# A change to a kernel

A Trainium2 kernel in Tile. Each change is traced through the code before it is run; then its result is given, and at the end why.

## The inputs

From the reference program:

~~~python
D_MODEL = 1024
BATCH = 1
SEQ = 256
DEPTH = 2
N_MIXERS = 2
RMS_EPS = 1e-6
FFN_HIDDEN = 2816
Q_BLOCK = 128
NEG = -1e30
MLA_HEADS = 16
MLA_Q_LORA = 384
MLA_KV_LORA = 256
MLA_NOPE = 64
MLA_ROPE = 32
MLA_V = 64
ROPE_THETA = 10000.0
NSA_HEADS = 16
NSA_GROUPS = 4
NSA_QK = 64
NSA_V = 64
CMP_BLOCK = 32
CMP_STRIDE = 16
CMP_HIDDEN = 128
SEL_BLOCK = 64
SEL_TOP_N = 16
WINDOW = 512
SEL_Q_CHUNK = 16
REL_BUCKETS = 32
REL_MAX_DIST = 128
DEPTH_2 = 1
MEM_LEN = 256
DA_HEADS = 8
DA_HEAD_DIM = 64
DA_QK = DA_HEADS * 2 * DA_HEAD_DIM
DA_V = DA_HEADS * 2 * DA_HEAD_DIM
SSD_EXPAND = 2
SSD_INNER = SSD_EXPAND * D_MODEL
SSD_HEAD_DIM = 64
SSD_HEADS = SSD_INNER // SSD_HEAD_DIM
SSD_GROUPS = 4
SSD_HEADS_PER_GROUP = SSD_HEADS // SSD_GROUPS
SSD_STATE = 128
SSD_CONV = 4
SSD_CHUNK = 128
SSD_CONV_DIM = SSD_INNER + 2 * SSD_GROUPS * SSD_STATE
XA_HEADS = 4
XA_HEAD_DIM = D_MODEL // XA_HEADS
D_FF = 2816
N_BRANCH = 2
NORM_EPS = 1e-6
SUBLN_EPS = 1e-5
_drawn_inputs = setup_inputs
def setup_inputs(seed=0):
    out = dict(first_inputs(seed))
    for name, value in second_inputs(seed + 1).items():
        if name != "x":
            out[name + "_2"] = value
    return out
def setup_inputs(seed=0):
    import zlib
    import numpy as np
    out = dict(_drawn_inputs(seed))
    spreads = {}
    factors = {'ffn_norm_a': 6.445,
     'mix_norm': 7.461,
     'ffn_norm_b': 7.504,
     'final_norm': 4.202,
     'mla_q_norm': 8.0,
     'mla_kv_norm': 8.0,
     'nsa_cmp_pos_k': 8.0,
     'ffn1_pre_g_2': 3.624,
     'ffn1_post_g_2': 5.114,
     'mix_pre_g_2': 2.88,
     'mix_post_g_2': 3.973,
     'b_gate_2': 8.0,
     'da_lambda_q1_2': 5.272,
     'da_lambda_k1_2': 8.0,
     'da_subln_g_2': 6.957,
     'ssd_conv_b_2': 3.891,
     'ssd_norm_g_2': 5.429,
     'xa_pre_g_2': 5.122,
     'xa_post_g_2': 20.623,
     'mem_norm_g_2': 3.28,
     'ffn2_pre_g_2': 31.783,
     'ffn2_post_g_2': 50.424,
     'nsa_cmp_pos_v': 4.361,
     'ssd_D_2': 8.0}
    for name, (base, spread) in spreads.items():
        noise = np.random.default_rng([zlib.crc32(name.encode()), seed]).standard_normal(out[name].shape)
        drawn = base * np.exp(spread * noise) if base else spread * noise
        out[name] = __import__('jax').numpy.asarray(drawn.astype(out[name].dtype))
    for name, factor in factors.items():
        out[name] = (out[name] * factor).astype(out[name].dtype)
    return out
~~~

## The kernel

This version passes the check below. Parts that the changes do not touch are left out, as marked.

~~~python
import contextlib
import math
from collections import deque
import numpy as np
import concourse.bass as bass
import concourse.tile as tile
from concourse import mybir
from concourse.masks import make_identity
F32 = mybir.dt.float32
F32R = mybir.dt.float32r
BF16 = mybir.dt.bfloat16
AF = mybir.ActivationFunctionType
# ... lines 13 to 16 left out
P = 128
D = 1024
# ... lines 19 to 24 stand in the diff
    def __getattr__(self, n):
        return self
# ... lines 27 to 34 left out
class Chunk:
    def __init__(self, stream, idx, hi, lo):
        self.stream, self.idx, self.hi, self.lo = stream, idx, hi, lo
# ... lines 38 to 44 stand in the diff
        self.loaded = self.split = self.next = self.oldest = 0
        self.freed = set()
        self.staged, self.ready = {}, {}
    def _load(self):
        k, j = self.k, self.loaded
        name, layer, k0, nk, c0, n = self.plan[j]
# ... lines 51 to 53 left out
        st = k.p_st.tile([P, self.SIZE], F32, name=f"st{j}", tag="st")
# ... lines 55 to 62 left out
        _, _, _, nk, _, n = self.plan[j]
        st = self.staged.pop(j)
        hi = k.p_hi.tile([P, self.SIZE], F32R, name=f"hi{j}", tag="hi")
        lo = k.p_lo.tile([P, self.SIZE], F32R, name=f"lo{j}", tag="lo")
# ... lines 67 to 74 left out
    def advance(self):
        if self.plan is None:
            return
        limit = min(self.oldest + self.BUFS, len(self.plan))
        while self.split < limit:
            self._split()
        while self.loaded < min(self.split + self.STAGE, len(self.plan)):
            self._load()
    def get(self, key):
        j = self.next
        self.next += 1
        if self.plan is None:
            self.order.append(key)
            return Chunk(self, j, Null(), Null())
        assert self.plan[j] == key, (self.plan[j], key)
        if self.split <= j:
            assert j < self.oldest + self.BUFS, "the weight buffers are all in use"
            while self.split <= j:
                self._split()
        hi, lo = self.ready.pop(j)
        return Chunk(self, j, hi, lo)
# ... lines 96 to 100 left out
class XT:
    _n = 0
    def __init__(self, hi, lo):
# ... lines 104 to 109 stand in the diff
        self.ws = Stream(self, plan)
        self.queue = deque()
# ... lines 112 to 116 left out
    def t(self, pool, shape, tag, dt=F32, bufs=None):
        return pool.tile(shape, dt, name=self.name(tag), tag=tag, bufs=bufs)
    def bank(self, tag, shape=(P, 512), dt=F32):
        pool = {"mm": self.ps_mm, "tp": self.ps_tp, "ac": self.ps_ac}[tag]
        return pool.tile(list(shape), dt, name=self.name(tag), tag=tag)
    def small(self, n=1):
        return self.p_s.tile([P, 16], F32, name=self.name("s"), tag="s")[:, :n]
    def defer(self, items, key, fn):
        self.queue.append([items + 1, key, fn])
# ... lines 126 to 130 left out
    def require(self, key):
        while any(e[1] == key for e in self.queue):
            self.queue.popleft()[2]()
# ... lines 134 to 147 left out
    def new_xt(self, pool, kt, tag, bufs=None):
        hi = self.t(pool, [P, kt, S], tag + "h", F32R, bufs)
        lo = self.t(pool, [P, kt, S], tag + "l", F32R, bufs)
        return XT(hi, lo)
    def transpose_into(self, src, kt, xt, tt, k0=0):
        nc = self.nc
        cols = slice(tt * P, tt * P + P)
        for a in range(0, kt, 4):
            n = min(4, kt - a)
            ps = self.bank("tp", (P, 4, P))
            for j in range(n):
                nc.tensor.transpose(ps[:, j], src[:, (a + j) * P : (a + j + 1) * P], self.ident)
            self.split_evac(xt, slice(k0 + a, k0 + a + n), cols, ps[:, :n])
    def rstd(self, ssq, n, eps, w=1):
        t = self.small(w)
        self.nc.gpsimd.tensor_scalar(t, ssq, 1.0 / n, eps, ALU.mult, ALU.add)
# ... lines 164 to 186 stand in the diff
        tail = min(tail, len(flat) - head)
        items = []
        for part in (flat[:head], *[[f] for f in flat[head : len(flat) - tail]], flat[len(flat) - tail :]):
            items += [(f, 0) for f in part] + [(f, 1) for f in part]
        chunks, psums = {}, {}
        for (b, c), tt in items:
            self.require((xt.id, tt))
            key = blocks[b][c]
            _, _, k0, nk, _, n = key
            if (b, c) not in chunks:
                chunks[b, c] = self.ws.get(key)
            ch = chunks[b, c]
            kk = sum(x[3] for x in blocks[b][:c])
            ktot = sum(x[3] for x in blocks[b])
            segs = [(a, min(n - a, 512)) for a in range(0, n, 512)]
            if (b, tt) not in psums:
                psums[b, tt] = [self.bank("mm") for _ in segs]
            ps = psums[b, tt]
            cols = slice(tt * P, tt * P + P)
            for k in range(nk):
                first, last = kk + k == 0, kk + k == ktot - 1
                xh, xl = xt.hi[:, k0 + k, cols], xt.lo[:, k0 + k, cols]
                for i, (a, w) in enumerate(segs):
                    nc.tensor.matmul(ps[i][:, :w], xh, ch.hi[:, k, a : a + w], start=first, stop=False)
                    nc.tensor.matmul(ps[i][:, :w], xh, ch.lo[:, k, a : a + w], start=False, stop=False)
                for i, (a, w) in enumerate(segs):
                    nc.tensor.matmul(ps[i][:, :w], xl, ch.hi[:, k, a : a + w], start=False, stop=last)
            if tt == 1:
# ... lines 215 to 245 stand in the diff
        with self.pool("ffn", 1) as pf, self.pool("ffn2", 2) as pf2:
            ht = self.new_xt(pf, FF // P, "ht")
            blocks, widths = [], []
# ... lines 249 to 294 stand in the diff
            kw["side"] = side
        return self.tc.tile_pool(name=self.name(name), bufs=bufs, **kw)
    def run(self, gen):
        for _ in gen:
            pass
    def both(self, main, back, ratio=1):
# ... lines 301 to 312 left out
        for _ in back:
            pass
    def mla(self, xt, pa, pb, finish):
        nc = self.nc
        cqT, ckvT = self.new_xt(pa, 3, "cq"), self.new_xt(pa, 2, "ckv")
        gq, gkv = self.t(pa, [P, 384], "gq"), self.t(pa, [P, 256], "gkv")
# ... lines 319 to 323 left out
        scale = 96 ** -0.5
        def rope(out, x, tt, h, kind):
            cos, sin = self.cos[:, kind, tt], self.sin[:, kind, tt]
            a = self.t(pb, [P, 4, 2, 16], "ra")
            b = self.t(pb, [P, 4, 2, 16], "rb")
            if not isinstance(cos, Null):
                cos = cos[:, None, None, :].to_broadcast([P, h, 2, 16])
                sin = sin[:, None, :].to_broadcast([P, h, 16])
            nc.vector.tensor_mul(a[:, :h], x, cos)
            nc.vector.tensor_mul(b[:, :h, 0], x[:, :, 1], sin)
            nc.vector.tensor_mul(b[:, :h, 1], x[:, :, 0], sin)
# ... lines 335 to 352 stand in the diff
                hs = slice(8 * b + 4 * i, 8 * b + 4 * i + 4)
                nc.scalar.activation(k[tt][:, hs, 0:64], x[:, :, 0:64], AF.Copy)
                nc.vector.tensor_copy(v[tt][:, hs], x[:, :, 64:128])
        def ev_q(b, tt, ps):
            x = ps[0][:, :384].rearrange("p (h c) -> p h c", h=4)
# ... lines 358 to 365 stand in the diff
        def qk(h):
            ps = self.bank("tp", (P, 4, P))
            for i, s in enumerate((q[0], q[1], k[0], k[1])):
                nc.tensor.transpose(ps[:96, i], s[:, h], self.ident)
            t = self.t(pb, [96, 4, P], "qkT")
            self.copy(t, ps[:96])
# ... lines 372 to 378 stand in the diff
            nc.tensor.matmul(ps[:, 128:384], self.identb, self.maskb, start=False, stop=True)
            st[h] = self.softmax(pb, ps, sums[:, 0, h : h + 1], sums[:, 1, h : h + 1])
        acc = {}
        def pv(h):
            pT = st.pop(h)
# ... lines 384 to 396 left out
        yield from self.pipe(16, [qk, scores, lambda h: st.__setitem__(h, self.p_transpose(pb, st.pop(h))), pv])
        oT = self.new_xt(self.p_xt, 8, "xt")
# ... lines 399 to 405 stand in the diff
        return ap.unsqueeze(len(shape) - 1).to_broadcast(shape)
    def pipe(self, n, stages):
        m = len(stages)
        for i in range(n + m - 1):
            for j in range(m - 1, -1, -1):
                if 0 <= i - j < n:
                    stages[j](i - j)
            yield
    def softmax(self, pool, ps, sum0, sum1):
        nc = self.nc
        nm = self.small(2)
# ... lines 417 to 422 left out
    def p_transpose(self, pool, p):
        nc = self.nc
        ps = self.bank("tp", (P, 4, P))
        for i in range(3):
            nc.tensor.transpose(ps[:, i], p[:, i * P : (i + 1) * P], self.ident)
# ... lines 428 to 453 stand in the diff
        null = isinstance(nc, Null)
        with self.pool("nsa", 1) as pa:
            vs, vw = self.t(pa, [P, 2, 256], "vs"), self.t(pa, [P, 2, 256], "vw")
            sg = self.t(pa, [P, 2, 48], "sg")
            qT = self.t(pa, [P, 8, S], "qT")
            kd = {n: self.t(pa, [P, 4, S], n) for n in ("ks", "kw")}
# ... lines 460 to 463 left out
            def ev_v(b, tt, ps):
# ... lines 465 to 467 left out
                else:
                    self.copy(vw[:, tt], ps[:, :256])
# ... lines 470 to 477 stand in the diff
                    for b in range(2):
# ... lines 479 to 485 stand in the diff
                    w2 = self.t(pc, [P, 2, 64], f"w2_{i}")
# ... lines 487 to 490 left out
                    ps = self.bank("tp")
                    nc.tensor.transpose(ps[:, :16], po, self.ident[:16, :16])
                    pT = self.t(pc2, [P, 16], "poT")
# ... lines 494 to 518 left out
                    else:
# ... lines 520 to 529 left out
                        for r in range(4):
                            rs = slice(32 * r, 32 * r + 32)
                            nc.vector.tensor_copy(vcb[rs, :, r], ps[rs])
                def ev_k(i, ps):
                    t = kd["ks" if i == 0 else "kw"]
                    for b in range(2):
                        src = ps[64 * b : 64 * b + 64]
                        self.copy(t[0:64, b::2, :], src, "act")
# ... lines 538 to 550 stand in the diff
            gates = sg.rearrange("p t (h b) -> p t h b", b=3)
            units = []
            for g in range(4):
                units.append(("c", g, 0))
                units += [("s", g, r) for r in range(4)] + [("w", g, r) for r in range(4)]
            tb, sums, st, acc = {}, {}, {}, {}
            def load_bias(g):
                tb[g] = self.t(pb, [P, 4, TW], "tb")
                if not null:
                    src = bass.AP(tensor=self.br.tensor, offset=self.br.offset + 4 * g * BRW,
                                  ap=[[1, P], [BRW, 4], [1, TW]])
                    nc.gpsimd.dma_start(tb[g], src)
            def scores(u):
                kind, g, r = units[u]
                h = 4 * g + r
                if kind == "c":
# ... lines 567 to 570 left out
                    sums["c", g] = self.t(pb, [P, 2, 4], "sc")
                    sums["s", g] = self.t(pb, [P, 2, 4], "ss")
# ... lines 573 to 579 stand in the diff
                s = self.t(pb, [P, 384], "s", bufs=3)
                m = self.small(2)
                for i, (c, w, k0) in enumerate(((0, 128, 128), (128, 256, 0))):
                    nc.vector.tensor_tensor_reduce(
                        out=s[:, c : c + w], in0=ps[:, c : c + w], in1=tb[g][:, r, TW - 1 - k0 : TW - 1 - k0 - w : -1], scale=1.0,
                        scalar=-3e38, op0=ALU.add, op1=ALU.max, accum_out=m[:, i : i + 1])
                nm = self.small(2)
                nc.vector.tensor_scalar_mul(nm, m, -1.0)
                su = sums[kind, g]
                for i, (c, w) in enumerate(((0, 128), (128, 256))):
                    nc.scalar.activation(s[:, c : c + w], s[:, c : c + w], AF.Exp, bias=nm[:, i : i + 1],
                                         accum_out=su[:, i, r : r + 1])
                st[u] = s
            def cmp_scores(u, g):
                s = self.t(pb, [P, 2, 4, 15], "cs")
                for b in range(2):
# ... lines 596 to 601 left out
                    for tt in range(2):
                        k0 = TW - 160 + 128 * tt
                        nc.vector.tensor_add(s[:, tt, b::2], ps[:, tt, :, 0:15],
                                             tb[g][:, b::2, k0 : k0 - 225 : -16])
                m = self.small(8).rearrange("p (t h) -> p t h", t=2)
                nc.vector.tensor_reduce(m, s, AX, ALU.max)
# ... lines 608 to 614 stand in the diff
                    va = va[:, :, None, :].to_broadcast([P, 2, 4, 15])
                nc.vector.tensor_mul(p[:, :, :, 0:15], s, va)
                st[u] = p
            def trans(u):
                kind, g, r = units[u]
                p = st.pop(u)
                if kind != "c":
                    st[u] = self.p_transpose(pb, p)
                    return
# ... lines 624 to 630 stand in the diff
                kind, g, r = units[u]
                pT = st.pop(u)
                if r == 0:
                    acc[0] = self.bank("ac", (P, 2, 4, 64))
# ... lines 635 to 646 left out
                hs = slice(4 * g, 4 * g + 4)
                co = self.small(8).rearrange("p (t h) -> p t h", t=2)
                nc.vector.reciprocal(co, sums[kind, g])
                nc.vector.tensor_mul(co, co, gates[:, :, hs, "csw".index(kind)])
                cb = self.bc(co, [P, 2, 4, 64])
# ... lines 652 to 661 stand in the diff
                for tt in range(2):
                    self.defer(tt, (oT.id, tt), lambda tt=tt: self.transpose_into(
                        o[:, tt].rearrange("p h c -> p (h c)"), 8, oT, tt))
                yield from self.lin_a(oT, self.wide("nsa_w_o", 0, 8), lambda b, tt, ps: finish(tt, ps))
    def mix(self, xt, finish):
        nc = self.nc
        null = isinstance(nc, Null)
        w = "w_in_2"
# ... lines 670 to 680 stand in the diff
                def ev_conv(i, ps):
                    xp = self.t(p2, [P, 2, S + 3], "x", bufs=3)
                    nc.gpsimd.memset(xp[:, :, 0:3], 0.0)
                    self.copy(xp[:, :, 3:], ps, "act")
                    for f in range(2):
                        c = 2 * i + f
                        o = xact[:, c]
                        nc.vector.tensor_scalar(o, xp[:, f, 0:S], taps[:, 0, c : c + 1], cbias[:, c : c + 1],
                                                ALU.mult, ALU.add)
                        for k in range(1, 4):
                            nc.vector.scalar_tensor_tensor(o, xp[:, f, k : k + S], taps[:, k, c : c + 1], o,
# ... lines 692 to 709 stand in the diff
                gn = {}
                def ev_z(b, tt, ps):
                    if tt == 0:
                        gn[b] = self.gain(W["ssd_norm_g_2"][0, b * 512 : b * 512 + 512], 512)
                    z = self.t(self.p_x, [P, D], "xn")[:, :512]
# ... lines 715 to 717 left out
                    ssq = self.small()
# ... lines 719 to 765 left out
    def zip(self, main, back, ratio=1):
        on = True
        for _ in main:
            for _ in range(ratio):
                if on:
                    try:
                        next(back)
                    except StopIteration:
                        on = False
            yield
# ... lines 776 to 784 stand in the diff
        nc.tensor.transpose(ps[:, 96:120], r2, self.ident[:24, :24])
        t = self.t(p1, [P, 5, 24], "taps")
# ... lines 787 to 793 left out
        nc.scalar.activation(u, a, AF.Exp, scale=-1.0)
# ... lines 795 to 806 left out
    def ssd(self, p1, p2, xact, sm):
        nc = self.nc
        null = isinstance(nc, Null)
        dt, a, cs, sx = sm["dt"], sm["a"], sm["cs"], sm["sx"]
        self.softplus(p1, dt)
        nc.vector.tensor_mul(a, dt, self.bmid(self.sa, [P, 2, 32]))
        ps = self.bank("tp", (P, 4, 32))
# ... lines 814 to 816 left out
        nc.vector.tensor_copy(cs, ps[:, 0:2])
        nc.scalar.activation(sx[:, 0], ps[:, 2], AF.Exp)
        nc.scalar.activation(sx[:, 1], ps[:, 1], AF.Exp)
# ... lines 820 to 826 stand in the diff
        st = {}
        def load(g, c):
            t = self.t(p2, [P, 8, P], "seg")
            if not null:
                src = self.cs_d[c, 8 * g : 8 * g + 8]
                src = bass.AP(tensor=src.tensor, offset=src.offset, ap=[[0, P], [P, 8], [1, P]])
                nc.gpsimd.dma_start(t, src)
            st["m", g, c] = t
        def prepare(g):
# ... lines 836 to 840 left out
            cb = self.t(p2, [P, 3, P], "cb")
# ... lines 842 to 865 left out
            nc.gpsimd.tensor_mul(m, m, self.bmid(st["cb", g][:, 2 * c], [P, 8, P]))
# ... lines 867 to 900 left out
        st, acc = {}, {}
# ... lines 902 to 942 left out
    def cross(self, xt, finish):
        nc = self.nc
        with self.pool("xa", 1) as pa, self.pool("xab", 2) as pb:
            kx, vx = self.t(pa, [P, 8, S], "kx"), self.t(pa, [P, 2, D], "vx")
            nc.gpsimd.dma_start(kx, self.kx_d)
            nc.gpsimd.dma_start(vx, self.vx_d)
            qT = self.t(pa, [P, 8, S], "qx")
            o = self.t(pa, [P, 2, 4, S], "ox")
# ... lines 951 to 970 stand in the diff
                nm = self.small()
                nc.vector.tensor_reduce(nm, ps[:, :S], AX, ALU.max, negate=True)
                p = self.t(pb, [P, S], "px")
                nc.scalar.activation(p, ps[:, :S], AF.Exp, bias=nm, accum_out=sums[:, tt, h : h + 1])
                st[u] = p
            def trans(u):
# ... lines 977 to 980 left out
                pT = self.t(pb, [P, 2, P], "pxT")
                self.copy(pT, ps)
                st[u] = pT
            def pv(u):
# ... lines 985 to 1013 left out
        rope = tab[:, 0:128].rearrange("p (f k t a) -> p f k t a", f=2, k=2, t=2)
# ... lines 1015 to 1020 left out
        self.mhalf = self.t(cst, [P, 16], "mhalf")
# ... lines 1022 to 1056 left out
        ps = self.bank("tp")
# ... lines 1058 to 1060 left out
    def program(self):
        tc, nc, w = self.tc, self.nc, self.w
        up = self.upto
        with (
# ... lines 1065 to 1070 left out
            self.pool("xt", 1) as self.p_xt,
            self.pool("gn", 2) as self.p_g,
            self.pool("xn", 2) as self.p_x,
            self.pool("sm", 16) as self.p_s,
# ... lines 1075 to 1081 stand in the diff
            self.kx_d = self.t(dr, [P, 8, S], "kxd")
            self.vx_d = self.t(dr, [P, 2, D], "vxd")
            self.h = [self.t(res, [P, D], f"h{t}") for t in range(2)]
            for tt in range(2):
                nc.sync.dma_start(self.h[tt], w["x"][0, tt * P : tt * P + P, :])
# ... lines 1087 to 1110 stand in the diff
            def stop(n):
                if up == n:
# ... lines 1113 to 1116 left out
            def ffn1(kind, i, fin):
                self.run(self.ffn(self.xt, (f"ffn_{kind}_w_gate", i, 0), (f"ffn_{kind}_w_up", i, 0),
                                  (f"ffn_{kind}_w_down", i), fin))
# ... lines 1120 to 1125 stand in the diff
                return
# ... lines 1127 to 1172 stand in the diff
def constants():
    half = 16
    inv = np.float32(10000.0) ** (-np.arange(half, dtype=np.float32) * np.float32(2.0) / np.float32(32))
    ang = np.arange(S, dtype=np.float32)[:, None] * inv.astype(np.float32)[None, :]
    sc = np.float32(96 ** -0.5)
    tab = np.zeros((P, TABW), np.float32)
    rope = np.zeros((P, 2, 2, 2, half), np.float32)
# ... lines 1180 to 1201 left out
    return {"c_tab": tab, "c_onehot": oh}
_OUT = ((1, S, D), "float32")
# ... lines 1204 to 1210 stand in the diff
        return Null()
def kernel(**inputs):
    import concourse.bacc as _bacc
    from concourse.bass_utils import run_bass_kernel_spmd as _run
# ... lines 1215 to 1224 left out
~~~

## The check

Each version is built for the chip and then run in the instruction-level simulator with its race detector on. The run must end, and the outputs must be finite and agree with the reference within bounds. A version can fail by a data race, a semaphore race, a deadlock, NaN or inf, wrong values, a read of memory that it has not written, or a refusal by the build. The simulator fills memory that was never written with NaN and refuses most reads of bytes that still belong to an earlier tile. Tile gives a tile its slot at its first write; tiles of one tag take their slots in the order in which the code first writes them, while other ready work may be reordered; a deadlock over slots is found when the kernel is built. The race detector takes semaphore waits and drains, with what follows from them, as order. Queue order serves between TensorE's matmuls and transposes, except in the row-tile case below; on another engine it does not order a compute instruction's write after an earlier compute instruction's read, whatever the distance. It also counts as data races, when nothing orders them, two engines on one PSUM bank and 32-partition quadrant, reads included; two matmuls from different row tiles of one tiling mode into one bank and quadrant; and two Pool instructions in which different Q7 cores both read or both write the same 16 partitions, the cores being counted from each operand's start partition. A wait on an engine's compute instruction covers its earlier compute instructions. Most reads of SBUF or PSUM bytes last written under another tensor's name are refused, padding included.

## Change 1, to the kernel above

~~~diff
--- before.py
+++ after.py
@@ -19,6 +19,7 @@
 S = 256
 FF = 2816
 NEG = -1e30
+MR = 6
 BRW = 528
 TW = 400
 class Null:
@@ -38,7 +39,7 @@
     def done(self):
         self.stream.release(self.idx)
 class Stream:
-    STAGE, BUFS, SIZE = 3, 4, 2048
+    STAGE, BUFS, SIZE = 6, 8, 1024
     def __init__(self, k, plan):
         self.k, self.plan = k, plan
         self.order = []
@@ -104,6 +105,7 @@
         self.hi, self.lo = hi, lo
         XT._n += 1
         self.id = XT._n
+        self.rs = {}
 class Kern:
     def __init__(self, nc, tc, w, out, plan, upto):
         self.nc, self.tc, self.w, self.out, self.upto = nc, tc, w, out, upto
@@ -164,23 +166,51 @@
         r = self.small(w)
         self.nc.gpsimd.tensor_tensor(r, t, self.mhalf[:, :w], ALU.pow)
         return r
-    def gain(self, ap, n=D):
+    def gain(self, ap, n=D, scale=None):
         g = self.t(self.p_g, [P, D], "g")[:, :n]
         self.nc.gpsimd.dma_start(g, self.rows(ap, n))
+        if scale is not None:
+            self.nc.gpsimd.tensor_scalar_mul(g, g, scale)
         return g
     def rows(self, ap, n):
         if isinstance(ap, Null):
             return ap
         return bass.AP(tensor=ap.tensor, offset=ap.offset, ap=[[0, P], [1, n]])
-    def norm_to(self, src, gain, xt, tt, delay, n=D, eps=1e-6):
+    def norm_to(self, src, gain, xt, tt, delay, n=D, eps=1e-6, pre=None):
         nc = self.nc
         xn = self.t(self.p_x, [P, D], "xn")
         ssq = self.small()
-        nc.scalar.activation(xn[:, :n], src, AF.Square, accum_out=ssq)
+        nc.scalar.activation(xn[:, :n], src, AF.Square, scale=1.0 if pre is None else pre, accum_out=ssq)
         r = self.rstd(ssq, n, eps)
+        if pre is not None:
+            nc.gpsimd.tensor_mul(r, r, pre)
         nc.vector.scalar_tensor_tensor(xn[:, :n], src, r, gain[:, :n], ALU.mult, ALU.mult)
         self.defer(delay, (xt.id, tt), lambda: self.transpose_into(xn, n // P, xt, tt))
-    def lin_a(self, xt, blocks, evac, head=2, tail=2):
+    def mean_square(self, halves):
+        m = self.small(2)
+        for i, x in enumerate(halves):
+            j = self.t(self.p_x, [P, 512], "sq", bufs=1)
+            self.nc.scalar.activation(j, x, AF.Square, scale=1.0 / 32, accum_out=m[:, i : i + 1])
+        return m
+    def rstd2(self, m, out=None):
+        t = self.small()
+        self.nc.gpsimd.scalar_tensor_tensor(t, m[:, 0:1], 1e-6, m[:, 1:2], ALU.add, ALU.add)
+        r = self.small() if out is None else out
+        self.nc.gpsimd.tensor_tensor(r, t, self.mhalf[:, :1], ALU.pow)
+        return r
+    def halves(self, x):
+        return [x[:, i * 512 : i * 512 + 512] for i in range(2)]
+    def feed(self, tt, gain, xt, late, delay=2):
+        nc, h = self.nc, self.h[tt]
+        if not late:
+            return self.norm_to(h, gain, xt, tt, delay)
+        xn = self.t(self.p_x, [P, D], "xn")
+        for x, y, g in zip(self.halves(xn), self.halves(h), self.halves(gain)):
+            nc.vector.tensor_mul(x, y, g)
+        self.defer(delay, (xt.id, tt), lambda: self.transpose_into(xn, 8, xt, tt))
+        xt.rs[tt] = self.t(self.p_xt, [P, 1], f"rs{tt}", bufs=2)
+        self.rstd2(self.mean_square(self.halves(h)), xt.rs[tt])
+    def lin_a(self, xt, blocks, evac, head=4, tail=4):
         nc = self.nc
         flat = [(b, c) for b, ch in enumerate(blocks) for c in range(len(ch))]
         head = min(head, len(flat))
@@ -215,31 +245,36 @@
                 ch.done()
             if c == len(blocks[b]) - 1:
                 evac(b, tt, psums.pop((b, tt)))
-            self.ws.advance()
+            if ((b, c), tt) == items[-1] or tt == 0 or (b, c) not in flat[len(flat) - tail :]:
+                self.ws.advance()
             self.tick()
             yield
-    def lin_b(self, xt, keys, evac):
+    def lin_b(self, xt, cols, evac):
         nc = self.nc
         self.require((xt.id, 0))
         self.require((xt.id, 1))
-        for i, key in enumerate(keys):
-            _, _, k0, nk, _, n = key
-            ch = self.ws.get(key)
+        for i, (name, layer, c0) in enumerate(cols):
+            chs = [self.ws.get(key) for key in self.block(name, layer, 8, c0, 256)]
             ps = self.bank("mm", (P, 2, S))
-            for f in range(n // P):
-                for k in range(nk):
-                    wh = ch.hi[:, k, f * P : (f + 1) * P]
-                    wl = ch.lo[:, k, f * P : (f + 1) * P]
+            for f in range(2):
+                for k in range(8):
+                    ch, j = chs[k // 4], k % 4
+                    wh = ch.hi[:, j, f * P : (f + 1) * P]
+                    wl = ch.lo[:, j, f * P : (f + 1) * P]
                     nc.tensor.matmul(ps[:, f], wh, xt.hi[:, k], start=k == 0, stop=False)
                     nc.tensor.matmul(ps[:, f], wh, xt.lo[:, k], start=False, stop=False)
-                    nc.tensor.matmul(ps[:, f], wl, xt.hi[:, k], start=False, stop=k == nk - 1)
-            ch.done()
+                    nc.tensor.matmul(ps[:, f], wl, xt.hi[:, k], start=False, stop=k == 7)
+            for ch in chs:
+                ch.done()
             evac(i, ps)
             self.ws.advance()
             self.tick()
             yield
-    def wide(self, name, layer, kt, step=2):
-        return [[(name, layer, k, step, 0, D) for k in range(0, kt, step)]]
+    def block(self, name, layer, kt, c0, n):
+        step = max(1, Stream.SIZE // n)
+        return [(name, layer, k, min(step, kt - k), c0, n) for k in range(0, kt, step)]
+    def wide(self, name, layer, kt):
+        return [self.block(name, layer, kt, 0, D)]
     def ffn(self, xt, gate, up, down, evac):
         nc = self.nc
         (gn, gl, g0), (un, ul, u0), (dn, dl) = gate, up, down
@@ -249,46 +284,36 @@
             for c in range(0, FF, 512):
                 n = min(512, FF - c)
                 for nm, ly, base in ((gn, gl, g0), (un, ul, u0)):
-                    if n == 512:
-                        blocks.append([(nm, ly, 0, 4, base + c, n), (nm, ly, 4, 4, base + c, n)])
-                    else:
-                        blocks.append([(nm, ly, 0, 8, base + c, n)])
+                    blocks.append(self.block(nm, ly, 8, base + c, n))
                     widths.append(n)
             silu = {}
             def ev(b, tt, ps):
                 n = widths[b]
                 if b % 2 == 0:
                     silu[tt] = self.t(pf2, [P, 512], f"silu{tt}")
-                    nc.scalar.activation(silu[tt][:, :n], ps[0][:, :n], AF.Silu)
+                    nc.scalar.activation(silu[tt][:, :n], ps[0][:, :n], AF.Silu, scale=xt.rs[tt])
                 else:
                     hid = self.t(pf2, [P, 512], "hid")
-                    nc.vector.tensor_mul(hid[:, :n], silu[tt][:, :n], ps[0][:, :n])
+                    nc.vector.scalar_tensor_tensor(hid[:, :n], ps[0][:, :n], xt.rs[tt], silu[tt][:, :n],
+                                                   ALU.mult, ALU.mult)
                     self.defer(1, (ht.id, tt), lambda: self.transpose_into(hid, n // P, ht, tt, (b // 2) * 4))
             yield from self.lin_a(xt, blocks, ev, tail=0)
             yield from self.lin_a(ht, self.wide(dn, dl, FF // P), lambda b, tt, ps: evac(tt, ps), head=0)
     def residual(self, tt, ps, scale):
-        for i in range(2):
-            h = self.h[tt][:, i * 512 : i * 512 + 512]
+        for h, x in zip(self.halves(self.h[tt]), ps):
             if scale == 1.0:
-                self.nc.vector.tensor_add(h, ps[i], h)
+                self.nc.vector.tensor_add(h, x, h)
             else:
-                self.nc.vector.scalar_tensor_tensor(h, ps[i], scale, h, ALU.mult, ALU.add)
-    def residual_norm(self, tt, ps, gain, scale):
-        nc = self.nc
+                self.nc.vector.scalar_tensor_tensor(h, x, scale, h, ALU.mult, ALU.add)
+    def residual_norm(self, tt, ps, gain):
+        nc = self.nc
+        m = self.mean_square(ps)
         xn = self.t(self.p_x, [P, D], "xn")
-        ssq = self.small(2)
-        for i in range(2):
-            nc.scalar.activation(xn[:, i * 512 : i * 512 + 512], ps[i], AF.Square, accum_out=ssq[:, i : i + 1])
-        tot = self.small()
-        nc.gpsimd.tensor_add(tot, ssq[:, 0:1], ssq[:, 1:2])
-        r = self.rstd(tot, D, 1e-6)
-        for i in range(2):
-            s = slice(i * 512, i * 512 + 512)
-            nc.vector.scalar_tensor_tensor(xn[:, s], ps[i], r, gain[:, s], ALU.mult, ALU.mult)
-        if scale == 1.0:
-            nc.vector.tensor_add(self.h[tt], xn, self.h[tt])
-        else:
-            nc.vector.scalar_tensor_tensor(self.h[tt], xn, scale, self.h[tt], ALU.mult, ALU.add)
+        for x, y, g in zip(self.halves(xn), ps, self.halves(gain)):
+            nc.vector.tensor_mul(x, y, g)
+        r = self.rstd2(m)
+        for h, x in zip(self.halves(self.h[tt]), self.halves(xn)):
+            nc.vector.scalar_tensor_tensor(h, x, r, h, ALU.mult, ALU.add)
     def pool(self, name, bufs, space=None, side=None):
         kw = {} if space is None else {"space": space}
         if side is not None:
@@ -335,18 +360,19 @@
             nc.vector.tensor_sub(out[:, :, 0:16], a[:, :h, 0], b[:, :h, 0])
             nc.vector.tensor_add(out[:, :, 16:32], a[:, :h, 1], b[:, :h, 1])
         def ev_in(b, tt, ps):
-            ps = ps[0]
+            ps, r = ps[0], xt.rs[tt]
             if b == 0:
-                self.norm_to(ps[:, :384], gq, cqT, tt, 1, 384)
+                self.norm_to(ps[:, :384], gq, cqT, tt, 1, 384, pre=r)
             else:
-                self.norm_to(ps[:, :256], gkv, ckvT, tt, 1, 256)
+                self.norm_to(ps[:, :256], gkv, ckvT, tt, 1, 256, pre=r)
                 kr = self.t(pb, [P, 1, 32], "kr")
-                rope(kr, ps[:, 256:288].rearrange("p (h a b) -> p h a b", h=1, a=2), tt, 1, 0)
+                ki = self.t(pb, [P, 32], "ki")
+                nc.scalar.activation(ki, ps[:, 256:288], AF.Copy, scale=r)
+                rope(kr, ki.rearrange("p (h a b) -> p h a b", h=1, a=2), tt, 1, 0)
                 src = kr if isinstance(kr, Null) else kr.to_broadcast([P, 16, 32])
                 nc.gpsimd.tensor_copy(k[tt][:, :, 64:96], src)
         m = "mla_w_in"
-        yield from self.lin_a(xt, [[(m, 0, 0, 4, 0, 384), (m, 0, 4, 4, 0, 384)],
-                                   [(m, 0, 0, 4, 384, 288), (m, 0, 4, 4, 384, 288)]], ev_in, tail=0)
+        yield from self.lin_a(xt, [self.block(m, 0, 8, 0, 384), self.block(m, 0, 8, 384, 288)], ev_in, tail=0)
         def ev_kv(b, tt, ps):
             for i in range(2):
                 x = ps[i].rearrange("p (h c) -> p h c", h=4)
@@ -358,8 +384,8 @@
             o = q[tt][:, 4 * b : 4 * b + 4]
             nc.scalar.activation(o[:, :, 0:64], x[:, :, 0:64], AF.Copy, scale=scale)
             rope(o[:, :, 64:96], x[:, :, 64:96].rearrange("p h (a b) -> p h a b", a=2), tt, 4, 1)
-        yield from self.lin_a(cqT, [[("mla_w_uq", 0, 0, 3, 384 * b, 384)] for b in range(4)], ev_q, tail=0)
-        yield from self.lin_a(ckvT, [[("mla_w_ukv", 0, 0, 2, D * b, D)] for b in range(2)], ev_kv, head=0, tail=0)
+        yield from self.lin_a(cqT, [self.block("mla_w_uq", 0, 3, 384 * b, 384) for b in range(4)], ev_q, tail=0)
+        yield from self.lin_a(ckvT, [self.block("mla_w_ukv", 0, 2, D * b, D) for b in range(2)], ev_kv, head=0, tail=0)
         o = self.t(pa, [P, 2, 16, 64], "o")
         sums = self.t(pa, [P, 2, 16], "sums")
         st = {}
@@ -372,7 +398,7 @@
             st[h] = t
         def scores(h):
             t = st.pop(h)
-            ps = self.bank("tp")
+            ps = self.bank("mm")
             nc.tensor.matmul(ps[:, 0:128], t[:, 0], t[:, 2], start=True, stop=False)
             nc.tensor.matmul(ps[:, 0:128], self.identb, self.maskb[:, 128:256], start=False, stop=True)
             nc.tensor.matmul(ps[:, 128:384], t[:, 1], t[:, 2:4], start=True, stop=False)
@@ -399,7 +425,7 @@
         for tt in range(2):
             x = o if isinstance(o, Null) else o[:, tt].rearrange("p h c -> p (h c)")
             self.defer(tt, (oT.id, tt), lambda x=x, tt=tt: self.transpose_into(x, 8, oT, tt))
-        yield from self.lin_a(oT, self.wide("mla_w_o", 0, 8), lambda b, tt, ps: finish(tt, ps), head=2, tail=2)
+        yield from self.lin_a(oT, self.wide("mla_w_o", 0, 8), lambda b, tt, ps: finish(tt, ps), head=4, tail=4)
     def bc(self, ap, shape):
         if isinstance(ap, Null):
             return ap
@@ -428,26 +454,26 @@
         pT = self.t(pool, [P, 3, P], "pT")
         self.copy(pT, ps[:, :3])
         return pT
-    def mem_kv(self, pm, pm2):
+    def mem_kv(self, pm):
         nc = self.nc
         mT = self.new_xt(pm, 8, "mt")
         g = self.gain(self.w["mem_norm_g_2"][0])
         for tt in range(2):
-            m = self.t(pm2, [P, D], "mem")
+            m = self.t(self.p_x, [P, D], "xn")
             nc.gpsimd.dma_start(m, self.w["mem_2"][0, tt * P : tt * P + P, :])
             self.norm_to(m, g, mT, tt, 1 + tt)
             yield
         def ev_k(i, ps):
-            t = self.t(pm2, [P, 2, S], "kvo")
+            t = self.t(self.p_x, [P, D], "xn")[:, :512].rearrange("p (f t) -> p f t", f=2)
             self.copy(t, ps)
             nc.gpsimd.dma_start(self.kx_d[:, 2 * i : 2 * i + 2], t)
         def ev_v(b, tt, ps):
-            t = self.t(pm2, [P, 512], "kvo")
+            t = self.t(self.p_x, [P, D], "xn")[:, :512]
             self.copy(t, ps[0])
             nc.gpsimd.dma_start(self.vx_d[:, tt, b * 512 : b * 512 + 512], t)
         n = "xa_w_kv_2"
-        yield from self.lin_a(mT, [[(n, 0, 0, 4, D + c, 512), (n, 0, 4, 4, D + c, 512)] for c in (0, 512)], ev_v, tail=0)
-        yield from self.lin_b(mT, [(n, 0, 0, 8, c, 256) for c in range(0, D, 256)], ev_k)
+        yield from self.lin_a(mT, [self.block(n, 0, 8, D + c, 512) for c in (0, 512)], ev_v, tail=0)
+        yield from self.lin_b(mT, [(n, 0, c) for c in range(0, D, 256)], ev_k)
     def nsa(self, xt, finish):
         nc = self.nc
         wn = "nsa_w_in"
@@ -470,8 +496,7 @@
                     nc.scalar.activation(sg[:, tt], ps[:, 256:304], AF.Exp, scale=-1.0)
                     nc.vector.tensor_scalar_add(sg[:, tt], sg[:, tt], 1.0)
                     nc.vector.reciprocal(sg[:, tt], sg[:, tt])
-            yield from self.lin_a(xt, [[(wn, 0, 0, 8, 1792, 256)],
-                                       [(wn, 0, 0, 4, 2304, 304), (wn, 0, 4, 4, 2304, 304)]], ev_v, tail=0)
+            yield from self.lin_a(xt, [self.block(wn, 0, 8, 1792, 256), self.block(wn, 0, 8, 2304, 304)], ev_v, tail=0)
             with self.pool("cmp", 1, side="right") as pc, self.pool("cmp2", 2, side="right") as pc2:
                 dup = [self.t(pc, [P, 4, S], f"dup{i}") for i in range(2)]
                 def ev_c(i, ps):
@@ -479,7 +504,7 @@
                         src = ps[64 * b : 64 * b + 64]
                         self.copy(dup[i][0:64, b::2, :], src, "act")
                         self.copy(dup[i][64:128, b::2, 0 : S - 1], src[:, :, 1:S], "dve")
-                yield from self.lin_b(xt, [(wn, 0, 0, 8, c, 256) for c in (1024, 1280)], ev_c)
+                yield from self.lin_b(xt, [(wn, 0, c) for c in (1024, 1280)], ev_c)
                 def compress(i, pos, w1n, w2n):
                     w1 = self.t(pc, [P, 16, P], "w1")
                     nc.gpsimd.dma_start(w1, self.w[w1n][0].rearrange("(k p) c -> p k c", p=P))
@@ -538,13 +563,13 @@
                         self.copy(t[64:128, b::2, :], src, "dve")
                 def ev_q(i, ps):
                     nc.scalar.activation(qT[:, 2 * i : 2 * i + 2], ps, AF.Copy, scale=0.125)
-                yield from self.lin_b(xt, [(wn, 0, 0, 8, 1536, 256)], ev_k)
+                yield from self.lin_b(xt, [(wn, 0, 1536)], ev_k)
                 compress(0, "nsa_cmp_pos_k", "nsa_cmp_w1_k", "nsa_cmp_w2_k")
-                yield from self.lin_b(xt, [(wn, 0, 0, 8, c, 256) for c in (0, 256)], ev_q)
+                yield from self.lin_b(xt, [(wn, 0, c) for c in (0, 256)], ev_q)
                 compress(1, "nsa_cmp_pos_v", "nsa_cmp_w1_v", "nsa_cmp_w2_v")
-                yield from self.lin_b(xt, [(wn, 0, 0, 8, c, 256) for c in (512, 768)],
+                yield from self.lin_b(xt, [(wn, 0, c) for c in (512, 768)],
                                       lambda i, ps: ev_q(i + 2, ps))
-                yield from self.lin_b(xt, [(wn, 0, 0, 8, 2048, 256)], lambda i, ps: ev_k(1, ps))
+                yield from self.lin_b(xt, [(wn, 0, 2048)], lambda i, ps: ev_k(1, ps))
             pb_cm = self.pool("nsab", 2)
             pb = pb_cm.__enter__()
             o = self.t(pa, [P, 2, 16, 64], "o")
@@ -573,7 +598,7 @@
                     sums["w", g] = self.t(pb, [P, 2, 4], "sw")
                     return cmp_scores(u, g)
                 half = slice(64 * (h % 2), 64 * (h % 2) + 64)
-                ps = self.bank("tp")
+                ps = self.bank("mm")
                 kt = kd["ks" if kind == "s" else "kw"][half, g]
                 nc.tensor.matmul(ps[:, 0:128], qT[half, h // 2, 0:128], kt[:, 0:128], start=True, stop=True)
                 nc.tensor.matmul(ps[:, 128:384], qT[half, h // 2, 128:256], kt, start=True, stop=True)
@@ -608,7 +633,7 @@
                 nc.vector.tensor_sub(s, s, self.bc(m, [P, 2, 4, 15]))
                 nc.scalar.activation(s, s, AF.Exp)
                 nc.vector.tensor_reduce(sums["c", g], s, AX, ALU.add)
-                p = self.t(pb, [P, 2, 4, 32], "pc")
+                p = self.t(pb, [P, 384], "s", bufs=3)[:, :256].rearrange("p (t r n) -> p t r n", t=2, r=4)
                 nc.gpsimd.memset(p, 0.0)
                 va = self.valid
                 if not null:
@@ -624,7 +649,7 @@
                 ps = self.bank("tp", (P, 2, P))
                 for tt in range(2):
                     nc.tensor.transpose(ps[:, tt], p[:, tt].rearrange("p r n -> p (r n)"), self.ident)
-                pT = self.t(pb, [P, 2, P], "pcT")
+                pT = self.t(pb, [P, 3, P], "pT")[:, :2]
                 self.copy(pT, ps)
                 st[u] = pT
             def pv(u):
@@ -652,10 +677,11 @@
                 if kind == "c":
                     nc.vector.tensor_mul(o[:, :, hs], a, cb)
                 else:
-                    t = self.t(pb, [P, 2, 4, 64], "ot")
+                    t = self.t(pb, [P, 2, 4, 64], "ot", bufs=1)
                     nc.vector.tensor_mul(t, a, cb)
                     nc.gpsimd.tensor_add(o[:, :, hs], o[:, :, hs], t)
-            yield from self.pipe(len(units), [scores, trans, pv])
+            with self.pool("mem", 1, side="right") as pm:
+                yield from self.zip(self.mem_kv(pm), self.pipe(len(units), [scores, trans, pv]), MR)
             pb_cm.__exit__(None, None, None)
             with self.pool("nsao", 1, side="right") as pr:
                 oT = self.new_xt(pr, 8, "oT")
@@ -670,11 +696,11 @@
         W = self.w
         with self.pool("qk", 1) as pq:
             qT, kT = self.t(pq, [P, 8, S], "qT"), self.t(pq, [P, 8, S], "kT")
-            sm = {n: self.t(pq, [P, 2, 32], n) for n in ("dt", "a", "cs", "sx")}
             py_cm = self.pool("y", 1)
             py = py_cm.__enter__()
             xact = self.t(py, [P, 24, S], "xact")
             with self.pool("ssd", 1, side="right") as p1, self.pool("ssd2", 2, side="right") as p2:
+                sm = {n: self.t(p1, [P, 2, 32], n) for n in ("dt", "a", "cs", "sx")}
                 taps, cbias = self.conv_taps(p1, p2)
                 def ev_dt(b, tt, ps):
                     nc.vector.tensor_add(sm["dt"][:, tt], ps[0][:, :32], self.dtb)
@@ -692,18 +718,18 @@
                                                            ALU.mult, ALU.add)
                     x2 = xact[:, 2 * i : 2 * i + 2]
                     nc.scalar.activation(x2, x2, AF.Silu)
-                yield from self.lin_a(xt, [[(w, 0, 0, 8, 8192, 32)]], ev_dt, tail=0)
-                yield from self.lin_b(xt, [(w, 0, 0, 8, 5120 + 256 * i, 256) for i in (*range(8, 12), *range(8))],
+                yield from self.lin_a(xt, [self.block(w, 0, 8, 8192, 32)], ev_dt, tail=0)
+                yield from self.lin_b(xt, [(w, 0, 5120 + 256 * i) for i in (*range(8, 12), *range(8))],
                                       lambda i, ps: ev_conv((i + 8) % 12, ps))
                 def ev_qk(i, ps):
                     if i < 4:
                         nc.scalar.activation(qT[:, 2 * i : 2 * i + 2], ps, AF.Copy, scale=0.125)
                     else:
                         self.copy(kT[:, 2 * i - 8 : 2 * i - 6], ps)
-                main = self.lin_b(xt, [(w, 0, 0, 8, 256 * i, 256) for i in range(8)], ev_qk)
+                main = self.lin_b(xt, [(w, 0, 256 * i) for i in range(8)], ev_qk)
                 yield from self.zip(main, self.ssd(p1, p2, xact, sm), 2)
             def two(c):
-                return [(w, 0, 0, 4, c, 512), (w, 0, 4, 4, c, 512)]
+                return self.block(w, 0, 8, c, 512)
             so_pool = contextlib.ExitStack()
             with self.pool("yt", 1, side="right") as pr:
                 yT = self.new_xt(pr, 16, "yT")
@@ -776,9 +802,9 @@
         yield from back
     def conv_taps(self, p1, p2):
         nc = self.nc
-        r = self.t(p2, [96, P], "cwr", bufs=1)
+        c = self.t(p2, [P, 3, P], "cb")
+        r, r2 = c[:96, 0], c[:24, 1]
         nc.gpsimd.dma_start(r, self.w["ssd_conv_w_2"][0].rearrange("k (t c) -> (k t) c", c=P))
-        r2 = self.t(p2, [24, P], "cbr", bufs=1)
         nc.gpsimd.dma_start(r2, self.w["ssd_conv_b_2"][0].rearrange("(t c) -> t c", c=P))
         ps = self.bank("tp")
         nc.tensor.transpose(ps[:, 0:96], r, self.ident[:96, :96])
@@ -820,7 +846,7 @@
         ps = self.bank("tp", (P, 2, P))
         for c in range(2):
             nc.tensor.matmul(ps[:32, c], a[:, c], self.tri, start=True, stop=True)
-        cst = self.t(p1, [32, 2, P], "cst")
+        cst = self.t(p2, [P, 3, P], "cb")[:32, 0:2]
         nc.vector.tensor_copy(cst, ps[:32])
         nc.gpsimd.dma_start(self.cs_d.rearrange("c h l -> h c l"), cst)
         yield
@@ -951,20 +977,23 @@
             sums = self.t(pa, [P, 2, 4], "sx")
             def ev_q(b, tt, ps):
                 q = self.t(pb, [P, 512], "qt", bufs=3)
-                nc.scalar.activation(q, ps[0], AF.Copy, scale=1.0 / 16)
+                nc.scalar.activation(q, ps[0], AF.Copy, scale=rq[tt])
                 def tr():
                     pt = self.bank("tp", (P, 4, P))
                     for j in range(4):
                         nc.tensor.transpose(pt[:, j], q[:, j * P : j * P + P], self.ident)
                     self.copy(qT[:, 4 * b : 4 * b + 4, tt * P : tt * P + P], pt)
                 self.defer(1, "qx", tr)
+            rq = [self.t(pa, [P, 1], f"rq{t}") for t in range(2)]
+            for tt in range(2):
+                nc.gpsimd.tensor_scalar_mul(rq[tt], xt.rs[tt], 1.0 / 16)
             n = "xa_w_q_2"
-            yield from self.lin_a(xt, [[(n, 0, 0, 4, c, 512), (n, 0, 4, 4, c, 512)] for c in (0, 512)], ev_q)
+            yield from self.lin_a(xt, [self.block(n, 0, 8, c, 512) for c in (0, 512)], ev_q)
             self.require("qx")
             st, acc = {}, {}
             def scores(u):
                 tt, h = divmod(u, 4)
-                ps = self.bank("tp")
+                ps = self.bank("mm")
                 for j in range(2):
                     nc.tensor.matmul(ps[:, :S], qT[:, 2 * h + j, tt * P : tt * P + P], kx[:, 2 * h + j],
                                      start=j == 0, stop=j == 1)
@@ -1075,7 +1104,6 @@
             self.pool("mm", 4, PSUM) as self.ps_mm,
             self.pool("tp", 3, PSUM) as self.ps_tp,
             self.pool("ac", 1, PSUM) as self.ps_ac,
-            tc.manual_schedule(),
         ):
             self.br = self.t(dr, [16, BRW], "brd")
             self.cs_d = self.t(dr, [2, 32, P], "csd")
@@ -1087,24 +1115,22 @@
             g = self.gain(w["ffn_norm_a"][0])
             self.setup(cst, None)
             self.ws.advance()
-            xt = self.new_xt(self.p_xt, 8, "xt")
+            self.xt = self.new_xt(self.p_xt, 8, "xt")
             for tt in range(2):
-                self.norm_to(self.h[tt], g, xt, tt, tt)
-            with self.pool("tmp", 1) as tmp:
-                self.setup2(cst, tmp)
-            self.xt = xt
-            def then(gain_ap, scale, post=None):
+                self.feed(tt, g, self.xt, True, tt)
+            def then(gain_ap, scale, post=None, late=True):
                 st = {}
                 def fin(tt, ps):
-                    if not st:
-                        st["p"] = None if post is None else self.gain(post)
+                    if tt == 0:
+                        if post is not None:
+                            st["p"] = self.gain(post, scale=None if scale == 1.0 else scale)
                         st["g"] = self.gain(gain_ap)
                         self.xt = self.new_xt(self.p_xt, 8, "xt")
                     if post is None:
                         self.residual(tt, ps, scale)
                     else:
-                        self.residual_norm(tt, ps, st["p"], scale)
-                    self.norm_to(self.h[tt], st["g"], self.xt, tt, 2)
+                        self.residual_norm(tt, ps, st["p"])
+                    self.feed(tt, st["g"], self.xt, late)
                 return fin
             def store(tt):
                 nc.gpsimd.dma_start(self.out[0, tt * P : tt * P + P, :], self.h[tt])
@@ -1120,6 +1146,8 @@
             ffn1("a", 0, then(w["mix_norm"][0], 0.5))
             if stop(1):
                 return
+            with self.pool("tmp", 1) as tmp:
+                self.setup2(cst, tmp)
             with self.pool("mla", 1) as pa, self.pool("mlab", 2) as pb:
                 self.run(self.mla(self.xt, pa, pb, then(w["ffn_norm_b"][0], 1.0)))
             if stop(2):
@@ -1127,46 +1155,44 @@
             ffn1("b", 0, then(w["ffn_norm_a"][1], 0.5))
             if stop(3):
                 return
-            ffn1("a", 1, then(w["mix_norm"][1], 0.5))
+            ffn1("a", 1, then(w["mix_norm"][1], 0.5, late=False))
             if stop(4):
                 return
             self.run(self.nsa(self.xt, then(w["ffn_norm_b"][1], 1.0)))
             if stop(5):
                 return
-            last = {}
+            gf, gn = self.gain(w["final_norm"]), self.gain(w["ffn1_pre_g_2"][0])
+            nc.gpsimd.tensor_mul(gn, gn, gf)
             def fin(tt, ps):
-                if not last:
-                    last["f"] = self.gain(w["final_norm"])
-                    last["g"] = self.gain(w["ffn1_pre_g_2"][0])
+                if tt == 0:
                     self.xt = self.new_xt(self.p_xt, 8, "xt")
                 self.residual(tt, ps, 0.5)
-                h = self.h[tt]
+                h, xt = self.h[tt], self.xt
                 xn = self.t(self.p_x, [P, D], "xn")
-                ssq = self.small()
-                nc.scalar.activation(xn, h, AF.Square, accum_out=ssq)
-                r = self.rstd(ssq, D, 1e-6)
-                nc.vector.scalar_tensor_tensor(h, h, r, last["f"], ALU.mult, ALU.mult)
-                self.norm_to(h, last["g"], self.xt, tt, 2)
+                for x, y, g in zip(self.halves(xn), self.halves(h), self.halves(gn)):
+                    nc.vector.tensor_mul(x, y, g)
+                self.defer(2, (xt.id, tt), lambda: self.transpose_into(xn, 8, xt, tt))
+                r = self.rstd2(self.mean_square(self.halves(h)))
+                nc.vector.scalar_tensor_tensor(h, h, r, gf, ALU.mult, ALU.mult)
+                xt.rs[tt] = self.t(self.p_xt, [P, 1], f"rs{tt}", bufs=2)
+                r2 = self.rstd2(self.mean_square(self.halves(h)))
+                nc.gpsimd.tensor_mul(xt.rs[tt], r, r2)
             ffn1("b", 1, fin)
             if stop(6):
                 return
             self.run(self.ffn(self.xt, ("ffn1_w_gu_2", 0, 0), ("ffn1_w_gu_2", 0, FF), ("ffn1_w_down_2", 0),
-                              then(w["mix_pre_g_2"][0], 0.5, w["ffn1_post_g_2"][0])))
+                              then(w["mix_pre_g_2"][0], 0.5, w["ffn1_post_g_2"][0], late=False)))
             if stop(7):
                 return
             self.run(self.mix(self.xt, then(w["xa_pre_g_2"][0], 1.0, w["mix_post_g_2"][0])))
             if stop(8):
                 return
-            with self.pool("mem", 1) as pm, self.pool("mem2", 2) as pm2:
-                self.run(self.mem_kv(pm, pm2))
             self.run(self.cross(self.xt, then(w["ffn2_pre_g_2"][0], 1.0, w["xa_post_g_2"][0])))
             if stop(9):
                 return
-            end = {}
+            ge = self.gain(w["ffn2_post_g_2"][0], scale=0.5)
             def fin2(tt, ps):
-                if not end:
-                    end["p"] = self.gain(w["ffn2_post_g_2"][0])
-                self.residual_norm(tt, ps, end["p"], 0.5)
+                self.residual_norm(tt, ps, ge)
                 store(tt)
             self.run(self.ffn(self.xt, ("ffn2_w_gu_2", 0, 0), ("ffn2_w_gu_2", 0, FF), ("ffn2_w_down_2", 0), fin2))
 TABW = 542
@@ -1204,7 +1230,7 @@
 def build(nc, aps, out, upto=None):
     dry = Kern(Null(), Null(), _Nulls(), Null(), None, upto)
     dry.program()
-    with tile.TileContext(nc) as tc:
+    with tile.TileContext(nc, schedule_with_timeline_sim=True) as tc:
         Kern(nc, tc, aps, out, dry.ws.order, upto).program()
 class _Nulls:
     def __getitem__(self, k):
~~~

### Trace

1. Hunks in order.
 - `MR = 6` is added; `Stream` goes from 3/4/2048 to 6/8/1024, changing tags `st`, `hi`, `lo`.
 - `XT.rs` is added. `gain` gets `scale`, `norm_to` gets `pre`. `mean_square` (tag `sq`, one slot), `rstd2`, `halves` and `feed` (tag `xn`, tag `rs{tt}`) are new.
 - `lin_a` takes head 4, tail 4 and withholds some `advance` calls. `lin_b` takes two chunks per column block; `block` sets chunk shapes.
 - `ffn`, `residual_norm` and MLA's `ev_in` apply the late row scale.
 - Score banks move from `tp` to `mm` in MLA, NSA and cross.
 - `mem_kv` loses pool `pm2` and draws memory rows and outputs from `p_x` tag `xn`. It is zipped with the NSA pipe.
 - NSA's `pc` and `pcT` share tags `s` and `pT`; `ot` gets one slot. In SSD, `sm`, `cwr`, `cbr` and `cst` move.
 - Cross uses `rq`. `program` drops `tc.manual_schedule()`, moves `setup2`, rewrites `fin`; `build` passes `schedule_with_timeline_sim=True`.

2. Stream sizes. Before, 3 x 8 KiB staged and 2 x 4 x 8 KiB split; now 6 x 4 KiB and 2 x 8 x 4 KiB. The sums are equal, 24 and 64 KiB. `block` gives step 1 at n=1024, 2 at 512 or 384, 3 at 304 or 288, 4 at 256, and `min(32, 8)` = 8 at 32. The largest chunk is 1024 elements, so every chunk fits.

3. Can `get` find all eight buffers held? The head holds four chunks across tt=0, and the tail holds four more. With eight chunks in `wide`, head and tail are 4 and 4. At the fourth tail chunk the head chunks have been released by tt=1, so `j < self.oldest + self.BUFS` holds. `lin_b` holds two. This closes.

4. Who writes `xt.rs` before it is read? `feed(..., True, ...)` fills both entries before the first FFN. `then` with default `late` fills them for MLA, `ffn_b`, layer 1's `ffn_a`, cross and `ffn2_w_gu_2`. `fin` fills them for `ffn1_w_gu_2`. NSA and `mix` read an xt made with `late=False`, in which the printed lines read no `rs`. For `fin`, `rs` is the product of r and r2, where r2 is computed after h is overwritten, which matches a double norm. This closes.

5. Arithmetic of the late scale. The `mean_square` scale is 1/32, so the squared sum is divided by 1024, and the two halves plus 1e-6 go to `pow`. In FFN, SiLU takes scale r and the up product takes r. In `norm_to` with `pre`, Square takes scale `pre` and the final factor is r times `pre`. The Trainium skill's ScalarE page allows scale as a [P, 1] pointer. The values agree.

6. Is a small Pool op on PSUM introduced? `rstd2`, `gain` and `rq` use only SBUF tiles. PSUM reads by `mean_square(ps)` are on ScalarE, and the multiplications are on VectorE with one PSUM input. This closes.

7. Tag `xn` in the FFN tails. `residual_norm(0)` takes one slot and `feed(0)` another, deferred with count 3. After `fin(0)` come that item's tick and four tt=1 items. The third tick therefore fires before `fin(1)`, emitting the transposes that free the slot. This closes.

8. Tag `xn` in `mem_kv`. The pool is still `self.pool("xn", 2) as self.p_x`. The lines are `m = self.t(self.p_x, [P, D], "xn")`, then `norm_to(m, g, mT, tt, 1 + tt)`, which takes its own `xn` and defers the transposes. At tt=0, m0 takes slot A and xn0 takes slot B. At tt=1, m1 takes A once m0 has been read by Square and the multiply. xn1 then needs B, since A is held by m1, its source. B is free only when the transposes of xn0 are done.
 Formerly m lay in `pm2`, so of `mem_kv`'s tiles only xn0 and xn1 used the two slots.

9. When are xn0's transposes emitted? `defer(1, ...)` waits for ticks or for `require`. `mem_kv` yields after each tt without a tick, and `zip` and `pipe`, as printed, contain none. Ticks are printed in `lin_a` and `lin_b` only. The first emission is thus `self.require((xt.id, tt))` at the start of `lin_a(mT, ...)`, the third advance of `mem_kv`. In code order the Square into xn1 precedes xn0's transposes.

10. Can reordering save it, now that `manual_schedule` is gone? By itself xn0's transpose does not read xn1, so an early issue is thinkable. The tags in between decide. `zip` with MR=6 runs:
 - main 1: tt=0; pipe steps 0 to 5;
 - main 2: tt=1; pipe steps 6 to 11;
 - main 3: `require`, then `transpose_into` with `self.bank("tp", (P, 4, P))`.

11. Trace steps 6 and 7. Square for tt=1 is the first write of xn1 and also of `ssq` from `self.small()`, tag `s` of `p_s`. Step 6 runs scores of unit 6, ("w", 0, 1): `m = self.small(2)`, the same tag, first written after that `ssq`. Tiles of a tag are first written in code order, so this m waits for the Square, although 16 slots exist. The softmax of unit 6 waits for m.
 Step 7 runs `trans` of unit 6: `p_transpose` takes a `tp` bank and first writes it from p, the result of that softmax. xn0's transposes take their `tp` bank later in the code, after steps 7 to 11, so they wait for unit 6's bank to be written.

12. The cycle: xn1's Square waits for slot B; slot B waits for xn0's transposes; those wait for their turn in `tp` behind unit 6's `p_transpose`; that waits for unit 6's small tile; that waits for `ssq` written by xn1's Square. Could unit 6 lie outside the pipe? There are 4 x 9 = 36 units, so steps 6 and 7 exist. Could the slots be more than two? `t` passes `bufs=None`, so the pool's 2 stands. No printed line breaks the loop.

13. Remaining places. `mem_kv`'s `lin_a` holds at most two `mm` banks open, leaving two for scores. `mem` opens on the right after the `cmp` pools close and closes before `nsab`. `gf` and `gn` fill both `g` slots, and no other gain is printed inside that FFN. `conv_taps` writes `c[:96, 0]` and `c[:24, 1]` by DMA before the transposes read those same ranges. None of these gives an earlier failure. The full NSA space total cannot be formed from the printed lines.

14. Weighing: the slot cycle in `mem_kv` follows on every schedule that keeps first-write order within the tags `xn`, `s` and `tp`. The other places close. Since a deadlock over slots is found when the kernel is built, the forecast is a deadlock at build, from memory rows sharing the two-slot `xn` tag with a deferred transpose.

Verdict before the run: it deadlocks (chance of passing: 10 in 100).

### Result

The version was refused by the build.

~~~text
ValueError: I-189: Engine Pool is invalid for TensorScalarPtr instruction. Must be DVE. A scalar_tensor_tensor runs only on the Vector engine (DVE), and the compiler refuses the program. Use nc.vector.scalar_tensor_tensor
  line 1234, in build: Kern(nc, tc, aps, out, dry.ws.order, upto).program()
  line 1120, in program: self.feed(tt, g, self.xt, True, tt)
  line 212, in feed: self.rstd2(self.mean_square(self.halves(h)), xt.rs[tt])
  line 197, in rstd2: self.nc.gpsimd.scalar_tensor_tensor(t, m[:, 0:1], 1e-6, m[:, 1:2], ALU.add, ALU.add)
~~~

## Trying a fix

The message refuses a `TensorScalarPtr` instruction on Pool, because `scalar_tensor_tensor` exists only on the Vector engine. The build was inside the first `feed(0, g, self.xt, True, 0)`, which calls `rstd2`. That new helper issues `self.nc.gpsimd.scalar_tensor_tensor` to form m0 + 1e-6 + m1 before the `pow`. The replaced `residual_norm` used only `tensor_add`, `tensor_scalar` and `tensor_tensor` on Pool. Step 6 looked at this helper for PSUM operands only, not for the opcode. A repair can supply the same sum on an engine that has the instruction. Moving this one line to `nc.vector` does so for all callers and keeps one instruction. Its operands are SBUF tiles that start at partition 0. No other printed line issues this instruction on Pool.

~~~diff
--- before.py
+++ after.py
@@ -195,5 +195,5 @@
     def rstd2(self, m, out=None):
         t = self.small()
-        self.nc.gpsimd.scalar_tensor_tensor(t, m[:, 0:1], 1e-6, m[:, 1:2], ALU.add, ALU.add)
+        self.nc.vector.scalar_tensor_tensor(t, m[:, 0:1], 1e-6, m[:, 1:2], ALU.add, ALU.add)
         r = self.small() if out is None else out
         self.nc.gpsimd.tensor_tensor(r, t, self.mhalf[:, :1], ALU.pow)
~~~

The Vector engine accepts the instruction, the value is unchanged, and Tile orders Vector's write before Pool's `pow`, so the refusal goes. No tile, slot or count is added. The build stopped before NSA, so the slot cycle of steps 8 to 12, between `xn`, `s` and `tp` in `mem_kv`, is untested and may show now. The space total with pool `mem` open beside `nsab` is also unproved. These hidden faults outweigh the safe edit. Chance of passing: 36 in 100.

The patched version deadlocked.

~~~text
DeadlockException: Deadlock detected!
Tile g_922_8231 (needed by I-8232, InstDMACopy from kernel.py::171) is waiting for a slot of tag 'g' of pool 'gn_8' (bufs=2); all of that tag's slots are held by g_595_6678, g_905_8135.
Tile tb_672_6907 (needed by I-6908, InstDMACopy from kernel.py::587) is waiting for a slot of tag 'tb' of pool 'nsab_590' (bufs=2); all of that tag's slots are held by tb_601_6690, tb_602_6692.
Tile hi254_7601 (needed by I-7603, InstActivation from kernel.py::69) is waiting for a slot of tag 'hi' of pool 'hi_4' (bufs=8); all of that tag's slots are held by hi246_6398, hi247_6402, hi248_6528, hi249_6532, hi250_6590, hi251_6594, hi252_6655, hi253_6659.
[cut]
~~~

### A second try, on top of the first

The refusal of the Pool opcode is gone; a deadlock that it hid now shows. Steps 8 to 12 foresaw it. The message is cut, and its printed lines name the tags `g`, `tb` and `hi`, which look like waiters behind the cycle. That g_595 is the memory gain is likely: its second multiply writes xn1. tb_601 and tb_602, bias tiles of the first two groups, stay held because the pipe stops near unit 6. The eight `hi` chunks, likely those of `ev_v`, wait for `mT`. The first cause is m sharing the two `xn` slots: m1 and xn0 hold both, while xn0's transposes are only emitted after tt=1. A repair must emit them before xn1's Square. A `require` after each yield does so without the space that a separate slot for m would take.

~~~diff
--- before.py
+++ after.py
@@ -464,4 +464,5 @@
             self.norm_to(m, g, mT, tt, 1 + tt)
             yield
+            self.require((mT.id, tt))
         def ev_k(i, ps):
             t = self.t(self.p_x, [P, D], "xn")[:, :512].rearrange("p (f t) -> p f t", f=2)
~~~

At main 2 xn0's transposes now come before m1 and xn1, and behind only the `tp` banks of steps 0 to 5, none of which needs xn1. Slot B is then freed, xn1's Square can write `ssq`, and unit 6 follows. For tt=1 the `require` falls just before `lin_a` starts, ahead of `lin_a`'s own for tt=1. No tile is added. Later phases, SSD with `sm` and `cb` moved, and races under the new schedule, remain unrun and are the main risk. Chance of passing: 70 in 100.

The patched version passed the check.

The run confirms both patches together in the check, not on a chip. They cure the faults: the sum runs on the Vector engine, and the first row tile's transposes precede the second Square. "A repair must emit them" is too strong, since a separate slot for m would also break the cycle. "Behind only the `tp` banks of steps 0 to 5" leaves out earlier banks. Given up: Pool for one sum, and the transposes' later place.

## Why change 1 failed

The rule comes from the build's message: a `scalar_tensor_tensor` runs only on the Vector engine. Before the change, `rstd` used `gpsimd.tensor_scalar` and a Pool `pow`, which the build accepts. No memory or order is involved, so the refusal falls on every build.

The slot cycle has its own rule: a tile waits for a slot of its tag until the last use of an earlier tile there, and tiles of one tag are first written in code order. Before, m had its slots in `pm2`, and `mem_kv` ran apart from the NSA pipe, so of `mem_kv`'s tiles only xn0 and xn1 took `xn` slots.

On a chip. The build refuses this version, so no program exists and nothing reaches a chip.

The trace in hindsight. Step 6 went wrong. It asked only whether a Pool instruction touched PSUM and closed on "`rstd2`, `gain` and `rq` use only SBUF tiles". That `scalar_tensor_tensor` is legal on `nc.gpsimd` was assumed. Step 5 followed the arithmetic of `rstd2` without looking at its engine either, and step 14 carried the error on in "The other places close". In the printed code every other `scalar_tensor_tensor` is on `nc.vector`.

The deadlock forecast in step 14 was not what the first build reported, because that build stopped earlier. With the opcode mended, the build did deadlock, and emitting the first row tile's transposes earlier was enough for the patched version to pass. That bears out steps 8 to 12, though the printed part of the message does not name `xn`.

Step 13 says that `mem` "closes before `nsab`"; the order of closing is right, but `nsab` was entered earlier and stays open around it.

To carry over. When a change adds an instruction on `nc.gpsimd`, check that the operation itself runs on that engine, besides the memory of its operands; a `scalar_tensor_tensor` must be on `nc.vector`. When a tile moves into a shared tag, check that the use that frees each slot does not itself wait, directly or through the first-write order of other tags, for the tile that needs that slot. A use that stands later in the code is harmful only where such a wait closes a cycle.
